# A change to a kernel

A Trainium2 kernel in raw Bass. Each change is traced through the code before it is run; then its result is given, and at the end why.

## The inputs

From the reference program:

~~~python
D_MODEL = 1024
BATCH = 1
SEQ = 512
DEPTH = 2
DEC_BATCH = 8
DEC_SEQ = 1
PAST_LEN = 2048
PAGE_SIZE = 128
N_A_LAYERS = DEPTH // 2
N_B_LAYERS = DEPTH - N_A_LAYERS
H_A = 4
DK_A = D_MODEL // 2 // H_A
DV_A = D_MODEL // H_A
QK_A = H_A * DK_A
VW_A = H_A * DV_A
GATE_RANK = 16
GATE_TAU = 16.0
GLA_CHUNK = 32
IN_A = 2 * QK_A + 2 * VW_A + GATE_RANK
H_B = 8
DH_B = D_MODEL // (2 * H_B)
DV_B = 2 * DH_B
KW_B = H_B * 2 * DH_B
VW_B = H_B * DV_B
Q_BLOCK = 128
N_EXPERTS = 16
N_GROUPS = 4
EXPERTS_PER_GROUP = N_EXPERTS // N_GROUPS
TOP_K = 2
D_FF_EXPERT = D_MODEL // 2
DEEPNORM_ALPHA = (2.0 * DEPTH) ** 0.25
DEEPNORM_BETA = (8.0 * DEPTH) ** -0.25
LN_EPS = 1e-5
RMS_EPS = 1e-6
NEG_BIG = -1e30
kernel_name = 'yoco_gla_diffattn_grouped_moe_step'
~~~

The reference program's inputs, by name, type and shape:

~~~text
x_prompt: float32 [1, 512, 1024]
x_sample: float32 [8, 1, 1024]
c_prompt: float32 [1, 1024]
c_sample: float32 [8, 1024]
state_gla: float32 [1, 8, 4, 128, 256]
cache_k: float32 [160, 128, 8, 128]
cache_v: float32 [160, 128, 8, 128]
page_table: int32 [8, 16]
w_ada: float32 [2, 1024, 6144]
b_ada: float32 [2, 6144]
ln_mix_g: float32 [2, 1024]
ln_mix_b: float32 [2, 1024]
ln_ffn_g: float32 [2, 1024]
ln_ffn_b: float32 [2, 1024]
w_in_a: float32 [1, 1024, 3088]
w_gate_up_a: float32 [1, 16, 512]
b_gate_a: float32 [1, 512]
gn_a: float32 [1, 256]
w_o_a: float32 [1, 1024, 1024]
w_ada_kv: float32 [1024, 2048]
b_ada_kv: float32 [2048]
w_kv: float32 [1024, 2048]
w_q_b: float32 [1, 1024, 1024]
lam_q1: float32 [1, 64]
lam_k1: float32 [1, 64]
lam_q2: float32 [1, 64]
lam_k2: float32 [1, 64]
subln_b: float32 [1, 128]
w_o_b: float32 [1, 1024, 1024]
w_router: float32 [1024, 16]
b_router: float32 [16]
w_exp_gate: float32 [2, 16, 1024, 512]
w_exp_up: float32 [2, 16, 1024, 512]
w_exp_down: float32 [2, 16, 512, 1024]
~~~

## The kernel

This version passes the check below. Parts that the changes do not touch are left out, as marked.

~~~python
import math
from contextlib import ExitStack, nullcontext
import numpy as np
import concourse.bass as bass
from concourse import mybir
F32 = mybir.dt.float32
I32 = mybir.dt.int32
ALU = mybir.AluOpType
ACT = mybir.ActivationFunctionType
AX = mybir.AxisListType
P = 128
D = 1024
KT = D // P
SEQ, NS = 512, 8
TOK = SEQ + NS
TILES = [(i, P) for i in range(SEQ // P)] + [(SEQ // P, NS)]
NTT = len(TILES)
PAST, PAGE = 2048, 128
PAGES = PAST // PAGE
HA, DKA, DVA, CH = 4, 128, 256, 32
HB, DHB, DVB = 8, 64, 128
# ... lines 22 to 27 left out
SLOT_TILES = (2 * TOK + NE * (P - 1)) // P
SLOTS = SLOT_TILES * P
MORE = SLOT_TILES - NE
# ... lines 31 to 34 left out
def m_semaphore(nc, name):
    s = nc.alloc_semaphore(name=name)
    held.append(s)
    return nullcontext(s)
# ... lines 39 to 47 left out
def allocate(nc, ctx):
    m = Mem()
    def sb(name, shape, dt=F32):
        return ctx.enter_context(nc.sbuf_tensor(name, shape, dt))
    m.x = sb("x_res", [P, NTT, D])
    m.xt = sb("xt", [P, KT, SEQ + 32])
    m.M = sb("arena_m", [P, 8 * D])
    m.mod = m.M[:, 0:6 * D].rearrange("p (s v n) -> p s v n", v=3, n=D)
    m.lnr = view(m.M, 6 * D, 2, D)
    m.ident = sb("ident", [P, P])
# ... lines 58 to 68 left out
    m.ct = view(m.small, 224, KT, 32)
    m.W = sb("arena_w", [P, 24576])
    m.R = sb("arena_r", [P, 9984])
    m.ps = [ctx.enter_context(nc.psum_tensor(f"ps{i}", [P, 512], F32)) for i in range(8)]
    m.psd = lambda n: m.ps[n]
    m.modD = nc.dram_tensor("mod_rows", (NVEC, NS + 1, D), F32).ap()
    m.xmD = nc.dram_tensor("xm_rows", (TOK, D), F32).ap()
# ... lines 76 to 80 left out
def view(t, off, *shape):
    n = int(np.prod(shape))
    v = t[:, off:off + n]
    if len(shape) == 2:
        return v.rearrange("p (a b) -> p a b", b=shape[1])
    if len(shape) == 3:
        return v.rearrange("p (a b c) -> p a b c", b=shape[1], c=shape[2])
    return v
def wait(eng, sem, value):
    if not isinstance(value, int) or value > 0:
        eng.wait_ge(sem, value)
def first_chunks(nc, ctx, m, name, src):
    m.wr = [view(m.W, u * 4096, KT, 512) for u in range(2)]
    return [(m.wr[c], src.rearrange("(p k) n -> p k n", k=KT)[:, :, c * 512:(c + 1) * 512],
             ctx.enter_context(m_semaphore(nc, f"{name}_w_in{c}"))) for c in range(2)]
def stage_constants(nc, ctx, m):
    s_z = ctx.enter_context(m_semaphore(nc, "const_filled"))
    s_id = ctx.enter_context(m_semaphore(nc, "ident_ok"))
    with nc.Block() as block:
        @block.gpsimd
        def _(g):
            nc.gpsimd.memset(m.ident[:, :], 0.0).then_inc(s_z, 1)
            nc.gpsimd.memset(m.ones[:, :], 1.0)
            nc.gpsimd.memset(m.mv[:, :, :], 1.0)
            nc.gpsimd.memset(m.xt[:, :, TOK:SEQ + 32], 0.0)
            g.wait_ge(s_z, 1)
            nc.gpsimd.affine_select(out=m.ident[:, :], in_=m.ident[:, :], compare_op=ALU.not_equal, fill=1.0,
                                    base=0, pattern=[[-1, P]], channel_multiplier=1).then_inc(s_id, 1)
        @block.vector
        def _(v):
            v.wait_ge(s_id, 1)
            nc.vector.tensor_reduce(out=m.fold[:, :], in_=m.ident[:, :].rearrange("p (g r) -> p r g", r=32), axis=AX.X, op=ALU.add)
def sample_parts(nc, m, bank, lhs, w):
    for k in range(KT):
        g = k % 4
        last = nc.tensor.matmul(bank[32 * g:32 * g + 32, :], lhs[:, k, :], w[:, k, :], start=(k < 4), stop=(k >= 4),
                                tile_position=(0, 32 * g))
# ... lines 118 to 120 left out
class Ada:
    COLS = 4 * 512
    STEPS = KT // 2
    def __init__(self, nc, ctx, m, a, name, groups, bufs, bias, rows, banks):
        sem = lambda n: ctx.enter_context(m_semaphore(nc, f"{name}_ada_{n}"))
        self.nc, self.m, self.groups = nc, m, groups
        self.bufs = [view(b, 0, 2, self.COLS) for b in bufs]
        self.bias, self.rows, self.banks = bias, rows, banks
        self.w_in = [sem(f"w_in{u}") for u in range(len(bufs))]
        self.b_in, self.used, self.mm, self.ev = (sem(n) for n in ("b_in", "used", "mm", "ev"))
        self.stored = [sem(f"stored{u}") for u in range(len(rows))]
# ... lines 132 to 137 left out
    def load(self, sp, s):
        n, q, u = s // self.STEPS, s % self.STEPS, s % len(self.bufs)
        if q == 0:
            wait(sp, self.mm, n)
            sp.dma_start(self.bias, self.src[n][1].unsqueeze(0)).then_inc(self.b_in, 16)
        wait(sp, self.used, s - len(self.bufs) + 1)
        sp.dma_start(self.bufs[u], self.src[n][0][:, 2 * q:2 * q + 2, :]).then_inc(self.w_in[u], 16)
    def product(self, pe, s):
        n, q, u = s // self.STEPS, s % self.STEPS, s % len(self.bufs)
        bank = self.banks[n % len(self.banks)]
        pe.wait_ge(self.w_in[u], 16 * (s // len(self.bufs) + 1))
        if q == 0:
            wait(pe, self.ev, n - len(self.banks) + 1)
            pe.wait_ge(self.b_in, 16 * n + 16)
            for g in range(4):
                self.nc.tensor.matmul(bank[32 * g:32 * g + 32, :], self.m.ones[0:1, 0:32], self.bias[:, 512 * g:512 * g + 512],
                                      start=True, stop=False, tile_position=(0, 32 * g))
        for k in range(2):
            for g in range(4):
                last = self.nc.tensor.matmul(bank[32 * g:32 * g + 32, :], self.m.ct[:, 2 * q + k, :],
                                             self.bufs[u][:, k, 512 * g:512 * g + 512], start=False,
                                             stop=(q == self.STEPS - 1 and k == 1), tile_position=(0, 32 * g))
        last.then_inc(self.used, 1)
        if q == self.STEPS - 1:
            pe.wait_ge(self.used, s + 1)
            pe.nop().then_inc(self.mm, 1)
    def evacuate(self, eng, copy, n):
        u = n % len(self.rows)
        eng.wait_ge(self.mm, n + 1)
        wait(eng, self.stored[u], 64 * (n // len(self.rows)))
        copy(self.rows[u], self.banks[n % len(self.banks)][:, :]).then_inc(self.ev, 1)
    def store(self, eng, n):
        eng.wait_ge(self.ev, n + 1)
        for g in range(4):
            eng.dma_start(self.m.modD[self.groups[n] + g // 2, :, (g % 2) * 512:(g % 2 + 1) * 512],
                          self.rows[n % len(self.rows)][32 * g:32 * g + NS + 1, :]).then_inc(self.stored[n % len(self.rows)], 16)
    def finish(self, eng):
        for u in range(len(self.rows)):
            wait(eng, self.stored[u], 64 * ((len(self.groups) + len(self.rows) - 1 - u) // len(self.rows)))
# ... lines 177 to 194 stand in the diff
        def _(pe):
            pe.wait_ge(c_in, 32)
            for k in range(KT):
                last = nc.tensor.transpose(m.ps[0][:, k * 16:k * 16 + NS + 1],
                                           crow.rearrange("b (p k) -> b k p", k=KT)[:, k, :],
# ... lines 200 to 218 stand in the diff
def stage_modulate(nc, ctx, m, name, vec, nvec, have=0, x_in=None, keep_rows=False, ahead=()):
    sem = lambda n: ctx.enter_context(m_semaphore(nc, f"{name}_{n}"))
    mod_in, gate_in, xm_ok, tr, cp = (sem(n) for n in ("mod_in", "gate_in", "xm_ok", "transposed", "copied"))
    rows_out = [sem(f"rows_out{u}") for u in range(2)]
    xm = [m.R[:, u * D:(u + 1) * D] for u in range(2)]
    with nc.Block() as block:
        @block.sync
        def _(sp):
            if not have:
                modulation_rows(sp, m, vec, 0, 2, mod_in)
            if have < nvec == 3:
                modulation_rows(sp, m, vec, 2, 3, gate_in)
            for buf, src, loaded in ahead:
                sp.dma_start(buf, src).then_inc(loaded, 16)
            if keep_rows:
                for i, r in TILES:
                    sp.wait_ge(xm_ok, i + 1)
                    sp.dma_start(m.xmD[i * P:i * P + r, :], xm[i % 2][0:r, :]).then_inc(rows_out[i % 2], 16)
                for u in range(2):
                    sp.wait_ge(rows_out[u], 16 * ((NTT + 1 - u) // 2))
            if have < nvec == 3:
                sp.wait_ge(gate_in, 32)
        @block.vector
        def _(v):
            if not have:
                v.wait_ge(mod_in, 32)
            if x_in is not None:
                v.wait_ge(x_in, 32)
            for i, r in TILES:
                kind = i // (NTT - 1)
# ... lines 249 to 257 left out
        def _(pe):
            for i, r in TILES:
# ... lines 260 to 262 left out
                for k in range(KT):
                    last = nc.tensor.transpose(m.ps[4 * (i % 2) + k // 4][:, (k % 4) * P:(k % 4) * P + r],
                                               xm[i % 2][0:r, :].rearrange("t (p k) -> t k p", k=KT)[:, k, :],
                                               m.ident[0:r, 0:r])
                last.then_inc(tr, 1)
        @block.scalar
        def _(s):
            for i, r in TILES:
                s.wait_ge(tr, i + 1)
                for n in range(2):
                    last = nc.scalar.copy(m.xt[:, 4 * n:4 * n + 4, i * P:i * P + r],
                                          m.ps[4 * (i % 2) + n][:, :].rearrange("p (k t) -> p k t", t=P)[:, :, 0:r])
                last.then_inc(cp, 1)
def stage_gla_project(nc, ctx, m, a, ahead):
    sem = lambda n: ctx.enter_context(m_semaphore(nc, f"glap_{n}"))
# ... lines 278 to 282 left out
    m.v = view(m.W, 8192, NTT, D)
    m.r = view(m.W, 13312, NTT, D)
    m.q = view(m.W, 18432, HA, TOK)
    m.k = view(m.W, 18432 + HA * TOK, HA, TOK)
    m.g = m.R[:, 0:HA * TOK]
    m.gp, m.gs = view(m.R, 0, SEQ // P, HA, P), view(m.R, HA * SEQ, HA, NS)
    t1 = m.R[:, HA * TOK:2 * HA * TOK]
    wgd = view(m.R, 2 * HA * TOK, KT, 16)
    wgu = m.R[0:16, 2 * HA * TOK + 128:2 * HA * TOK + 640]
    gd = m.R[0:16, 2 * HA * TOK + 640:2 * HA * TOK + 640 + TOK]
    bg = m.small[:, 0:HA]
    w_src = a["w_in_a"][0].rearrange("(p k) n -> p k n", k=KT)
    ada = Ada(nc, ctx, m, a, "glap", [2, 4, 12, 6], [m.M[:, u * 4096:(u + 1) * 4096] for u in range(2)], m.R[0:1, 7680:7680 + Ada.COLS],
              [m.R[:, 6656 + 512 * u:7168 + 512 * u] for u in range(2)], [m.ps[6], m.ps[7], m.ps[2], m.ps[3]])
    with nc.Block() as block:
        @block.sync
        def _(sp):
            ada_next = {2: range(0, 5), 3: range(5, 9), 4: range(9, 13), 5: range(13, 16)}
            for c in range(1, 6):
                if c >= 2:
                    for step in ada_next[c]:
                        ada.load(sp, step)
# ... lines 305 to 315 left out
        def _(pe):
            for c in range(2):
                pe.wait_ge(w_in[c], 16)
                for h in range(HA):
# ... lines 320 to 322 left out
                    for k in range(KT):
                        w = m.wr[c][:, k, h * P:(h + 1) * P]
                        nc.tensor.matmul(m.ps[n % 2][:, :], w, m.xt[:, k, 0:SEQ], start=(k == 0), stop=(k == KT - 1))
                        last = nc.tensor.matmul(m.ps[2 + n % 2][:, 0:NS], w, m.xt[:, k, SEQ:TOK],
                                                start=(k == 0), stop=(k == KT - 1))
                    last.then_inc(qk_mm, 1)
                    ada.product(pe, n)
            pe.wait_ge(g_in, 48)
            pe.wait_ge(qk_ev, 2 * HA)
            for k in range(KT):
                nc.tensor.matmul(m.ps[0][0:16, :], wgd[:, k, :], m.xt[:, k, 0:SEQ], start=(k == 0), stop=(k == KT - 1))
                last = nc.tensor.matmul(m.ps[1][0:16, 0:NS], wgd[:, k, :], m.xt[:, k, SEQ:TOK],
# ... lines 335 to 337 left out
            for h in range(HA):
                if h >= 1:
                    pe.wait_ge(z_ev, h)
                nc.tensor.matmul(m.ps[2][:, :], wgu[:, h * P:(h + 1) * P], gd[:, 0:SEQ], start=True, stop=True)
                nc.tensor.matmul(m.ps[3][:, 0:NS], wgu[:, h * P:(h + 1) * P], gd[:, SEQ:TOK],
                                 start=True, stop=True).then_inc(z_mm, 1)
            for c in range(4):
                pe.wait_ge(w_in[c % 2], 16 * (c // 2 + 2))
                wait(pe, sh_cp, c)
                sample_parts(nc, m, m.ps[0], m.xt[:, :, SEQ:SEQ + 32], m.wr[c % 2]).then_inc(sh_mm, 1)
                for i in range(NTT - 1):
                    n = c * (NTT - 1) + i
                    wait(pe, *((v_ev, n - 3) if n - 4 < 2 * (NTT - 1) else (r_ev, n - 3 - 2 * (NTT - 1))))
                    if n == 2:
                        pe.wait_ge(ada.ev, 2)
                        pe.wait_ge(z_ev, HA)
                    for k in range(KT):
                        last = nc.tensor.matmul(m.ps[4 + n % 4][:, :], m.xt[:, k, i * P:(i + 1) * P],
                                                m.wr[c % 2][:, k, :], start=(k == 0), stop=(k == KT - 1))
                    last.then_inc(vr_mm, 1)
                    if n >= 2 and n < 10:
                        ada.product(pe, 2 * HA + n - 2)
# ... lines 360 to 363 left out
        def _(s):
            for n in range(2 * HA):
                s.wait_ge(qk_mm, n + 1)
                dst = (m.q, m.k)[n // HA]
                scale = DKA ** -0.5 if n < HA else 1.0
                nc.scalar.activation(dst[:, n % HA, 0:SEQ], m.ps[n % 2][:, :], ACT.Copy, scale=scale)
                nc.scalar.activation(dst[:, n % HA, SEQ:TOK], m.ps[2 + n % 2][:, 0:NS], ACT.Copy,
                                     scale=scale).then_inc(qk_ev, 1)
                if n == HA:
                    ada.store(s, 0)
            ada.store(s, 1)
# ... lines 375 to 377 left out
            nc.scalar.activation(t1, t1, ACT.Exp, scale=-1.0).then_inc(ex, 1)
            s.wait_ge(ex, 1)
            nc.scalar.activation(t1, t1, ACT.Ln, bias=1.0).then_inc(ln, 1)
            for c in range(4):
                s.wait_ge(sh_mm, c + 1)
                wait(s, sm_mm, c)
                nc.scalar.copy(shares, m.ps[0][:, :]).then_inc(sh_cp, 1)
# ... lines 385 to 392 left out
                if 1 <= c <= 2:
                    ada.store(s, 1 + c)
            ada.finish(s)
        @block.vector
        def _(v):
            for n in range(2):
                ada.evacuate(v, nc.vector.tensor_copy, n)
            v.wait_ge(gd_mm, 1)
            nc.vector.tensor_copy(gd[:, 0:SEQ], m.ps[0][0:16, :])
            nc.vector.tensor_copy(gd[:, SEQ:TOK], m.ps[1][0:16, 0:NS]).then_inc(gd_ev, 1)
# ... lines 403 to 406 left out
            for c in range(2):
# ... lines 408 to 411 left out
                if c == 1:
                    ada.evacuate(v, nc.vector.tensor_copy, 2)
# ... lines 414 to 419 left out
                    ada.evacuate(v, nc.vector.tensor_copy, 3)
def stage_gla_prompt(nc, ctx, m, a):
    sem = lambda n: ctx.enter_context(m_semaphore(nc, f"gla_{n}"))
    fill_ok, tab_ok, zero_ok = sem("fill_ok"), sem("tab_ok"), sem("zero_ok")
    dif_ok, exp_ok, fac_ok, kl_tr, kl_ok, at_mm, at_ok, ds_mm, s_ok, o_mm, o_ev, s_out = (
        sem(n) for n in ("dif_ok", "exp_ok", "fac_ok", "kl_tr", "kl_ok", "at_mm", "at_ok", "ds_mm", "s_ok", "o_mm",
                         "o_ev", "s_out"))
    y_fill = sem("y_fill")
    NSUB = P // CH
    NTL = SEQ // P
    off = [HA * TOK]
    def take(*shape):
        v = view(m.R, off[0], *shape)
# ... lines 433 to 438 left out
    S = [view(m.W, u * D, HA, DVA) for u in range(2)]
    QM, KM, L1, L2, QE, KL = ([view(m.W, 2 * D + (6 * u + j) * 512, HA, P) for u in range(2)] for j in range(6))
# ... lines 441 to 448 left out
    with nc.Block() as block:
# ... lines 450 to 458 left out
        def _(v):
# ... lines 460 to 480 left out
            def products(i):
# ... lines 482 to 490 left out
                for n, y in enumerate((k, q)):
                    half = halves(L2[u])[:, :, n, :]
                    V.tensor_tensor(half, halves(y)[:, :, n, :], half, ALU.mult)
# ... lines 494 to 530 left out
        def _(s):
            def exponents(i):
# ... lines 533 to 538 left out
                nc.scalar.activation(KM[u], dmid[u], ACT.Exp, scale=-1.0)
# ... lines 540 to 543 left out
            def key_rows(i):
                s.wait_ge(kl_tr, i + 1)
                wait(s, ds_mm, i - 1)
                nc.scalar.copy(kls[i % 2], kl_ps[i % 2]).then_inc(kl_ok, 1)
            def output(i):
                s.wait_ge(o_mm, i + 1)
                for n in range(2):
                    last = nc.scalar.copy(m.v[:, i, n * 512:(n + 1) * 512], m.ps[6 + n][:, :])
# ... lines 552 to 565 left out
        def _(pe):
            def factors(i):
# ... lines 568 to 570 left out
                for h in range(HA):
                    last = nc.tensor.transpose(kl_ps[u][:, h, :], KL[u][:, h, :], m.ident[:, :])
                last.then_inc(kl_tr, 1)
                wait(pe, at_ok, i - 1)
                for h in range(HA):
                    for c in range(NSUB):
                        r = slice(c * CH, (c + 1) * CH)
                        nc.tensor.matmul(at_ps[u][r, h, r], KM[u][:, h, r], QM[u][:, h, r], start=True, stop=True,
                                         tile_position=(0, c * CH))
                    for c in range(0, NSUB, 2):
                        s_, t_ = slice(c * CH, (c + 1) * CH), slice((c + 1) * CH, (c + 2) * CH)
                        nc.tensor.matmul(at_ps[u][s_, h, t_], L1[u][:, h, s_], L1[u][:, h, t_], start=True, stop=True,
                                         tile_position=(0, c * CH))
                for h in range(HA):
                    last = nc.tensor.matmul(at_ps[u][0:P // 2, h, P // 2:P], L2[u][:, h, 0:P // 2], L2[u][:, h, P // 2:P],
                                            start=True, stop=True, tile_position=(0, 0))
# ... lines 587 to 621 left out
def stage_gla_sample(nc, ctx, m, a):
    sem = lambda n: ctx.enter_context(m_semaphore(nc, f"glas_{n}"))
# ... lines 624 to 626 left out
    st = view(m.W, 0, NS * HA, DVA)
    off = HA * TOK
    eg = view(m.R, off, HA, NS)
    qsel = view(m.R, off + 32, HA, NS * NS)
# ... lines 631 to 633 left out
    with nc.Block() as block:
# ... lines 635 to 654 left out
        def _(v):
            nc.vector.memset(qsel, 0.0)
            v.drain()
            nc.vector.tensor_copy(qsel[:, :, 0:NS * NS:NS + 1], m.q[:, :, SEQ:TOK]).then_inc(qs_ok, 1)
            v.wait_ge(eg_ok, 1)
            for b in range(NS):
# ... lines 661 to 665 left out
                for h in range(HA):
                    last = nc.vector.scalar_tensor_tensor(
                        out=st[:, b * HA + h, :], in0=m.ps[2 * (b % 2) + h // 2][:, (h % 2) * DVA:(h % 2 + 1) * DVA],
                        scalar=m.k[:, h, SEQ + b:SEQ + b + 1], in1=st[:, b * HA + h, :], op0=ALU.mult, op1=ALU.add)
# ... lines 670 to 674 left out
        def _(pe):
# ... lines 676 to 685 left out
            for b in range(NS):
# ... lines 687 to 689 left out
                for h in range(HA):
                    last = nc.tensor.matmul(m.ps[4 + h][32 * h:32 * h + NS, 0:DVA], qsel[:, h, b * NS:(b + 1) * NS],
                                            st[:, b * HA + h, :], start=(b == 0), stop=(b == NS - 1),
                                            tile_position=(0, 32 * h))
            last.then_inc(o_mm, 1)
def stage_mix_output(nc, ctx, m, name, groups, gain, gate_r, factor, w_o, ln_rows, gate_vec, next_vec):
    sem = lambda n: ctx.enter_context(m_semaphore(nc, f"{name}_{n}"))
    gn_in, w_in, eps_ok, sq_ok, sd_ok, row_ok, tr, cp, mm, ev, sh_mm, sh_cp = (sem(n) for n in
        ("gn_in", "w_in", "eps_ok", "sq_ok", "sd_ok", "row_ok", "tr", "cp", "mm", "ev", "sh_mm", "sh_cp"))
# ... lines 699 to 704 left out
    w = view(m.W, 0, KT, D)
    order = [TILES[-1]] + TILES[:-1]
    ln = LayerNorm(nc, ctx, m, name)
    with nc.Block() as block:
# ... lines 709 to 723 left out
        def _(s):
            def transposed(s, n):
                i, r = order[n]
                s.wait_ge(tr, n + 1)
                for c in range(2):
                    last = nc.scalar.copy(m.xt[:, 4 * c:4 * c + 4, i * P:i * P + r],
# ... lines 730 to 732 left out
            for n, (i, r) in enumerate(order):
                s.wait_ge(sq_ok, n + 1)
                nc.scalar.activation(ss[0:r, i, :], ss[0:r, i, :], ACT.Sqrt, scale=1.0 / width, bias=m.small[0:r, 500:501]).then_inc(sd_ok, 1)
# ... lines 736 to 739 left out
                if n == 2:
                    s.wait_ge(sh_mm, 1)
                    for c in range(2):
                        last = nc.scalar.copy(shares[c], m.ps[4 + c][:, :])
# ... lines 744 to 749 left out
        def _(v):
# ... lines 751 to 779 left out
            for n, (i, r) in enumerate(order):
                v.wait_ge(mm, n + 1)
                banks = (6, 7) if n == 0 else (4, 5) if n % 2 else (6, 7)
                ln.mixed(v, i, r, [m.ps[b] for b in banks]).then_inc(ev, 1)
                ln.stats(v, i, r)
                if n:
                    ln.shift(v, *order[n - 1])
            ln.shift(v, *order[-1])
        @block.tensor
        def _(pe):
            def transpose(n):
                i, r = order[n]
                pe.wait_ge(row_ok, n + 1)
                wait(pe, cp, n - 1)
                for k in range(KT):
                    last = nc.tensor.transpose(m.ps[2 * (n % 2) + k // 4][:, (k % 4) * P:(k % 4) * P + r],
                                               m.v[0:r, i, :].rearrange("t (p k) -> t k p", k=KT)[:, k, :],
                                               m.ident[0:r, 0:r])
                last.then_inc(tr, 1)
            def project(n):
                i, r = order[n]
                pe.wait_ge(cp, n + 1)
                wait(pe, ev, n - 1)
                for c in range(2):
                    for k in range(KT):
                        last = nc.tensor.matmul(m.ps[(4 if n % 2 else 6) + c][0:r, :], m.xt[:, k, i * P:i * P + r],
# ... lines 806 to 811 left out
            for n in range(2):
                last = sample_parts(nc, m, m.ps[4 + n], m.xt[:, :, SEQ:SEQ + 32], w[:, :, n * 512:(n + 1) * 512])
# ... lines 814 to 823 left out
class LayerNorm:
    def __init__(self, nc, ctx, m, name):
        sem = lambda n: ctx.enter_context(m_semaphore(nc, f"{name}_ln_{n}"))
        self.nc, self.m = nc, m
        self.var_ok, self.sd_ok, self.bias_ok, self.scaled = (sem(n) for n in ("var_ok", "sd_ok", "bias_ok", "scaled"))
        self.gained, self.done = sem("gained"), sem("done")
# ... lines 830 to 853 left out
    def shift(self, v, i, r):
        nc, m = self.nc, self.m
        self.scales += 1
        v.wait_ge(self.scaled, self.scales)
        nc.vector.tensor_tensor(m.x[0:r, i, :], m.x[0:r, i, :], m.lnr[0:r, 0, :], ALU.mult).then_inc(self.gained, 1)
    def offset(self, g, i, r):
# ... lines 860 to 862 left out
        nc.gpsimd.tensor_tensor(m.x[0:r, i, :], m.x[0:r, i, :], m.lnr[0:r, 1, :], ALU.add).then_inc(self.done, 1)
    def scalar(self, s, i, r):
# ... lines 865 to 867 left out
        nc.scalar.activation(m.rs[0:r, 0, i:i + 1], m.mv[0:r, i, 1:2], ACT.Sqrt, bias=m.small[0:r, 501:502]).then_inc(self.sd_ok, 1)
        s.wait_ge(self.bias_ok, self.sds)
        nc.scalar.activation(m.x[0:r, i, :], m.x[0:r, i, :], ACT.Identity, scale=m.rs[0:r, 0, i:i + 1],
                             bias=m.rs[0:r, 1, i:i + 1]).then_inc(self.scaled, 1)
def expert_weights(nc, ctx, m, l, a):
    return [(n, [view(m.W, (2 * j + u) * 4096, k, 4096 // k) for u in range(2)], a[f"w_exp_{n}"][l],
             [ctx.enter_context(m_semaphore(nc, f"moe{l}_{n}_in{u}")) for u in range(2)], k)
            for j, (n, k) in enumerate((("gate", KT), ("up", KT), ("down", FF // P)))]
def load_expert(sp, m, weights, tile, u, free=None):
# ... lines 877 to 882 left out
def stage_route(nc, ctx, m, l, a, weights):
    sem = lambda n: ctx.enter_context(m_semaphore(nc, f"route{l}_{n}"))
    w_in, ln_in, tab, mm, ev, sel_ok, rk_mm, hot_ok, idx_mm, tri_ok = (sem(n) for n in
        ("w_in", "ln_in", "tab", "mm", "ev", "sel_ok", "rk_mm", "hot_ok", "idx_mm", "tri_ok"))
    ex_ok, wz_ok, sh_mm, sh_cp = (sem(n) for n in ("ex_ok", "wz_ok", "sh_mm", "sh_cp"))
    off = [2 * D]
    def take(*shape):
        v = view(m.R, off[0], *shape)
# ... lines 891 to 894 left out
    before = take(NTT + 1, NE)
# ... lines 896 to 914 left out
    with nc.Block() as block:
# ... lines 916 to 970 left out
        def _(s):
            s.wait_ge(sh_mm, 1)
            nc.scalar.copy(shares[:, 0:SEQ], m.ps[0][:, :]).then_inc(sh_cp, 1)
            s.wait_ge(ev, 1)
            nc.scalar.activation(E, L, ACT.Exp).then_inc(ex_ok, 1)
        @block.vector
        def _(v):
# ... lines 978 to 988 left out
            V.tensor_copy(shares[:, SEQ:SEQ + 32], m.ps[1][:, 0:32]).then_inc(sh_cp, 1)
# ... lines 990 to 998 left out
            V.tensor_tensor(L, L, bc(A1), ALU.subtract).then_inc(ev, 1)
# ... lines 1000 to 1078 left out
            half = MORE // 2
# ... lines 1080 to 1102 left out
def stage_experts(nc, ctx, m, l, weights):
    sem = lambda n: ctx.enter_context(m_semaphore(nc, f"moe{l}_{n}"))
    x_in, y_out = ([sem(f"{n}{u}") for u in range(2)] for n in ("x_in", "y_out"))
    x_tr, x_cp, gu_mm, zeroed, e_ok, h_ok, h_tr, h_cp, d_mm, y_v, y_s = (sem(n) for n in
# ... lines 1107 to 1130 left out
    with nc.Block() as block:
# ... lines 1132 to 1142 left out
        def _(g):
            def step(i, u, t):
                if t is None or t >= 2:
                    g.wait_ge(x_tr, 2 * i + u - 1)
                nc.gpsimd.tensor_copy(ixc[u], m.idx[:, bass.ds(2 * i + u, 1)])
                g.drain()
                g.indirect_dma_start(out=xg[u], out_offset=None, in_=m.xmD,
                                     in_offset=bass.IndirectOffsetOnAxis(ap=ixc[u], axis=0)).then_inc(x_in[u], 16)
# ... lines 1151 to 1154 left out
        def _(pe):
            def x_transpose(i, u, first):
                pe.wait_ge(x_in[u], 16 * i + 16)
                if not first:
                    pe.wait_ge(x_cp, 2 * i + u)
# ... lines 1160 to 1162 left out
                last.then_inc(x_tr, 1)
# ... lines 1164 to 1170 left out
            def both_halves(done, full, product):
                product(0).then_inc(done, 1)
                with pe.If_ne(full.val, 0):
                    product(1).then_inc(done, 1)
                with pe.Else():
                    pe.nop().then_inc(done, 1)
            def is_full(tile):
                return pe.value_load(m.full[0:1, tile], min_val=0, max_val=1)
            def down(u, n, wd_value, full):
# ... lines 1180 to 1183 left out
                def product(a):
                    for k in range(FT):
                        for c in range(2):
                            at = 64 * (a if c == 0 else 1 - a)
                            last = nc.tensor.matmul(psy[c][at:at + 64, :], ht[u][:, k, 64 * (1 - a):64 * (2 - a)],
                                                    wd[u][:, k, c * 512:(c + 1) * 512],
                                                    start=(k == 0), stop=(k == FT - 1), tile_position=(0, at))
                    return last
                both_halves(d_mm, full, product)
            def step(i, u, t):
                n = 2 * i + u
                full = is_full(bass.ds(n, 1))
                pe.wait_ge(x_cp, n + 1)
# ... lines 1197 to 1200 left out
                def product(a):
                    for k in range(KT):
                        for ps, w, at in ((psg, wg, 64 * a), (psu, wu, 64 * (1 - a))):
                            last = nc.tensor.matmul(ps[at:at + 64, :], xgt[u][:, k, 64 * a:64 * (a + 1)], w[u][:, k, :],
                                                    start=(k == 0), stop=(k == KT - 1), tile_position=(0, at))
                    return last
# ... lines 1207 to 1221 left out
        def _(s):
            def x_copy(u, n):
                s.wait_ge(x_tr, n + 1)
                wait(s, gu_mm, 2 * n - 2)
                for c in range(2):
                    last = nc.scalar.copy(xgt[u][:, 4 * c:4 * c + 4, :], pst[c][:, :].rearrange("p (k t) -> p k t", t=P))
                last.then_inc(x_cp, 1)
            def h_copy(u, n):
                s.wait_ge(h_tr, n + 1)
                wait(s, d_mm, 2 * n - 2)
                nc.scalar.copy(ht[u], psh[:, :].rearrange("p (k t) -> p k t", t=P)).then_inc(h_cp, 1)
            def y_store(u, n, done):
                s.wait_ge(d_mm, 2 * n + 2)
                wait(s, y_out[u], done)
                nc.scalar.copy(ys[u][0:64, 512:1024], psy[1][64:128, :])
                nc.scalar.copy(ys[u][64:128, 512:1024], psy[1][0:64, :]).then_inc(y_s, 1)
# ... lines 1238 to 1240 left out
            def step(i, u, t):
# ... lines 1242 to 1249 left out
                if t != LAST:
                    x_copy(1 - u, n + 1)
                if t != 0:
                    y_store(1 - u, n - 1, 16 * (i + u - 1))
            x_copy(0, 0)
# ... lines 1255 to 1258 left out
        def _(v):
# ... lines 1260 to 1263 left out
            def y_copy(u, n, done):
                v.wait_ge(d_mm, 2 * n + 2)
                wait(v, y_out[u], done)
# ... lines 1267 to 1277 left out
def stage_combine(nc, ctx, m, l, a, stores=None, next_vec=None, ada_groups=()):
    sem = lambda n: ctx.enter_context(m_semaphore(nc, f"comb{l}_{n}"))
# ... lines 1280 to 1284 left out
    ada = ada_groups and Ada(nc, ctx, m, a, f"comb{l}", ada_groups, [m.W[:, u * 4096:(u + 1) * 4096] for u in range(4)],
                             m.R[0:1, 7 * D:9 * D], [m.R[:, 4 * D + 512 * u:4 * D + 512 * (u + 1)] for u in range(2)],
                             [m.ps[0], m.ps[1]])
    with nc.Block() as block:
        @block.tensor
        def _(pe):
            for step in range(len(ada_groups) * Ada.STEPS):
                ada.product(pe, step)
        @block.gpsimd
        def _(g):
            for i, r in TILES:
# ... lines 1296 to 1301 left out
                if i >= 3:
                    ln.offset(g, *TILES[i - 3])
            for i, r in TILES[-3:]:
                ln.offset(g, i, r)
        @block.vector
        def _(v):
            nc.vector.memset(m.small[:, 501:502], LN_EPS).then_inc(w_ok, 1)
            for i, r in TILES:
# ... lines 1310 to 1316 left out
                if i:
                    ln.shift(v, *TILES[i - 1])
            ln.shift(v, *TILES[-1])
        @block.scalar
        def _(s):
            def weigh(i, r):
                s.wait_ge(y_in[i % 2], 32 * (i // 2 + 1))
                y1 = y[i % 2][0]
                nc.scalar.activation(y1[0:r, :], y1[0:r, :], ACT.Copy, scale=m.wts[0:r, 0, i:i + 1]).then_inc(y1_ok, 1)
            s.wait_ge(w_ok, 1)
            weigh(*TILES[0])
            for i, r in TILES:
                if i + 1 < NTT:
                    weigh(*TILES[i + 1])
                ln.scalar(s, i, r)
            for n in range(len(ada_groups)):
                ada.evacuate(s, nc.scalar.copy, n)
                ada.store(s, n)
            if ada_groups:
                ada.finish(s)
        @block.sync
        def _(sp):
            for step in range(len(ada_groups) * Ada.STEPS):
                ada.load(sp, step)
# ... lines 1341 to 1343 left out
            if stores is not None:
                for i, r in TILES:
                    sp.wait_ge(ln.done, i + 1)
# ... lines 1347 to 1350 left out
def stage_shared_kv(nc, ctx, m, a, ahead, next_vec):
    sem = lambda n: ctx.enter_context(m_semaphore(nc, f"kv_{n}"))
    w_in = [loaded for _, _, loaded in ahead]
    mm, ev, out, mod_in = sem("mm"), sem("ev"), sem("stored"), sem("next_mod_in")
    sh_mm, sh_cp, sm_mm, sm_ev = (sem(n) for n in ("sh_mm", "sh_cp", "sm_mm", "sm_ev"))
    shares = m.R[:, 6144:6656]
    m.kk = view(m.W, 13312, NTT, D)
    m.vv = view(m.W, 18432, NTT, D)
    w_src = a["w_kv"].rearrange("(p k) n -> p k n", k=KT)
    with nc.Block() as block:
        @block.sync
        def _(sp):
# ... lines 1363 to 1366 left out
            for j, (t, name) in enumerate(((m.kk, "k"), (m.vv, "v"))):
                sp.wait_ge(ev, 2 * (NTT - 1) * (j + 1))
# ... lines 1369 to 1375 left out
        def _(pe):
            for c in range(4):
                pe.wait_ge(w_in[c % 2], 16 * (c // 2 + 1))
                wait(pe, sh_cp, c)
                sample_parts(nc, m, m.ps[0], m.xt[:, :, SEQ:SEQ + 32], m.wr[c % 2]).then_inc(sh_mm, 1)
                for i in range(NTT - 1):
                    n = c * (NTT - 1) + i
                    wait(pe, ev, n - 3)
                    for k in range(KT):
                        last = nc.tensor.matmul(m.ps[4 + n % 4][:, :], m.xt[:, k, i * P:(i + 1) * P],
# ... lines 1386 to 1391 left out
        def _(s):
            for c in range(4):
                s.wait_ge(sh_mm, c + 1)
                wait(s, sm_mm, c)
                nc.scalar.copy(shares, m.ps[0][:, :]).then_inc(sh_cp, 1)
                s.wait_ge(sm_mm, c + 1)
                nc.scalar.copy((m.kk, m.vv)[c // 2][0:NS, NTT - 1, (c % 2) * 512:(c % 2 + 1) * 512],
                               m.ps[1][0:NS, :]).then_inc(sm_ev, 1)
        @block.vector
        def _(v):
            for c in range(4):
                for i in range(NTT - 1):
                    n = c * (NTT - 1) + i
                    v.wait_ge(mm, n + 1)
                    nc.vector.tensor_copy((m.kk, m.vv)[c // 2][:, i, (c % 2) * 512:(c % 2 + 1) * 512],
                                          m.ps[4 + n % 4][:, :]).then_inc(ev, 1)
def stage_queries(nc, ctx, m, a, ahead):
    sem = lambda n: ctx.enter_context(m_semaphore(nc, f"q_{n}"))
    w_in = [loaded for _, _, loaded in ahead]
    mm, ev, smm, sev, qs_out, l_in, l_sum, l_exp, l_row, l_mm, tab0, tab1, tab2, tab3 = (sem(n) for n in
        ("mm", "ev", "smm", "sev", "qs_out", "l_in", "l_sum", "l_exp", "l_row", "l_mm", "tab0", "tab1", "tab2", "tab3"))
    m.qt = view(m.R, 0, HB, SEQ)
# ... lines 1414 to 1416 left out
    C, CP, GRP, NP = 2 * HB, 32, 4, PAGES + 1
    m.sample_at = 23552
    nd = m.W[:, m.sample_at + 580:m.sample_at + 580 + PAGES]
    m.bt = view(m.W, m.sample_at + NP * C, NP, C)
    m.lw = view(m.W, m.sample_at + 600, GRP, CP)
# ... lines 1422 to 1434 left out
    with nc.Block() as block:
# ... lines 1436 to 1445 left out
        def _(g):
            nc.gpsimd.iota(m.dist, pattern=[[1, SEQ]], base=P - SEQ, channel_multiplier=-1,
                           allow_small_or_imprecise_dtypes=True).then_inc(tab0, 1)
            g.wait_ge(tab0, 1)
            nc.gpsimd.affine_select(out=m.dist, in_=m.dist, compare_op=ALU.is_ge, fill=NEG, base=SEQ - P,
                                    pattern=[[-1, SEQ]], channel_multiplier=1).then_inc(tab1, 1)
# ... lines 1452 to 1475 left out
        def _(pe):
            for c in range(2):
                pe.wait_ge(w_in[c], 16)
                for j in range(4):
                    n = 4 * c + j
                    wait(pe, ev, n - 1)
                    for k in range(KT):
                        last = nc.tensor.matmul(m.ps[n % 2][:, :], m.wr[c][:, k, j * P:(j + 1) * P], m.xt[:, k, 0:SEQ],
# ... lines 1484 to 1486 left out
                sample_parts(nc, m, m.ps[5], m.xt[:, :, SEQ:SEQ + 32], m.wr[c]).then_inc(sh_mm, 1)
# ... lines 1488 to 1492 left out
        def _(s):
            for n in range(HB):
                s.wait_ge(mm, n + 1)
                nc.scalar.activation(m.qt[:, n, :], m.ps[n % 2][:, :], ACT.Copy, scale=DHB ** -0.5).then_inc(ev, 1)
            for c in range(2):
                s.wait_ge(smm, c + 1)
                nc.scalar.activation(qs[:, c * 512:(c + 1) * 512], m.ps[2 + c][0:NS, :], ACT.Copy,
                                     scale=DHB ** -0.5).then_inc(sev, 1)
# ... lines 1501 to 1530 left out
def stage_attention(nc, ctx, m, a):
    sem = lambda n: ctx.enter_context(m_semaphore(nc, f"at_{n}"))
# ... lines 1533 to 1544 left out
    NQ = SEQ // P
    C, CP = 2 * HB, 32
    NP = PAGES + 1
    base = 4608
    khr = view(m.R, base, NQ, P)
# ... lines 1550 to 1560 left out
    xtf = m.xt[:, :, :].rearrange("p k t -> p (k t)")
# ... lines 1562 to 1564 left out
    NV, NPOOL = NP - len(g_pages), len(g_pages)
# ... lines 1566 to 1568 left out
    S, BT, lw = view(m.W, o1, NP, C), m.bt, m.lw
# ... lines 1570 to 1574 left out
    PR = view(m.R, base + 1536, NP, CP)
# ... lines 1576 to 1579 left out
    def seqs(eng, body):
        body(0)
        body(1)
        with eng.Fori(2, NS - 1) as b:
            body(b)
        body(NS - 1)
    with nc.Block() as block:
# ... lines 1587 to 1645 left out
        def _(pe):
            def k_transpose(h):
                pe.wait_ge(kr_ok, h + 1)
                wait(pe, kt_ok, h)
                for j in range(NQ):
                    last = nc.tensor.transpose(KT_B[:, j * P:(j + 1) * P], khr[:, j, :], m.ident[:, :])
                last.then_inc(k_tr, 1)
            def finish(u, i, h):
                pe.wait_ge(c_ok, u + 1)
                wait(pe, c_cp, u)
                for j in range(i + 1):
                    last = nc.tensor.transpose(CT_B[:, j * P:(j + 1) * P], SP[i % 2][0][:, j * P:(j + 1) * P], m.ident[:, :])
                last.then_inc(c_tr, 1)
                pe.wait_ge(c_cp, u + 1)
                wait(pe, o_ev, u)
                for j in range(i + 1):
                    last = nc.tensor.matmul(O_B[:, (i % 2) * DVB:(i % 2 + 1) * DVB], ct[i % 2][:, j * P:(j + 1) * P],
                                            m.vv[:, j, bass.ds(h * DVB, DVB)], start=(j == 0), stop=(j == i))
                last.then_inc(o_mm, 1)
            def values(b, p):
                half = p % 2
# ... lines 1667 to 1669 left out
                bufs = vp[2 * half:2 * half + 2]
# ... lines 1671 to 1674 left out
                elif isinstance(b, int) and b == NS - 1 and p >= 2:
                    pe.wait_ge(v_in[half], 32 * (VG // 2 * b + 2))
                else:
                    pe.wait_ge(v_in[half], 32 * (VG // 2 * b + p // 2 + 1))
                for n in range(2):
                    c = slice(n * 512, (n + 1) * 512)
                    for j in (2 * p, 2 * p + 1):
                        g = j % GRP
                        last = nc.tensor.matmul(PSO[n][g * CP:(g + 1) * CP, :], PR[:, j, :], bufs[j % 2][:, c],
                                                start=(j < GRP), stop=(j >= PAGES - GRP and g > 0), tile_position=(0, g * CP))
                if p == VG - 1:
                    pe.wait_ge(vn_in, 16 * b + 16)
                    for n in range(2):
                        last = nc.tensor.matmul(PSO[n][0:CP, :], PR[:, PAGES, :], vn[:, n * 512:(n + 1) * 512],
                                                start=False, stop=True, tile_position=(0, 0))
# ... lines 1690 to 1696 left out
            def softmax(b):
                pe.wait_ge(mx_ok, b + 1)
                nc.tensor.transpose(MISC[0:C, 0:P], m1, m.ident[:, :]).then_inc(mx_tr, 1)
# ... lines 1700 to 1703 left out
            def body(b):
                st = isinstance(b, int)
                for i in range(NQ):
# ... lines 1707 to 1721 left out
                    if i:
                        finish(u - 1, i - 1, b)
# ... lines 1724 to 1728 left out
                finish(NQ * b + NQ - 1, NQ - 1, b)
# ... lines 1730 to 1737 left out
        def _(s):
            def stage(h):
                wait(s, k_tr, h)
                nc.scalar.copy(khr, m.kk[:, 0:NQ, bass.ds(h * P, P)]).then_inc(kr_ok, 1)
            def q_copy(h):
                wait(s, sc_mm, NQ * h)
                nc.scalar.copy(qh, m.qt[:, bass.ds(h, 1), :].rearrange("p a t -> p (a t)"))
            def k_copy(h):
                s.wait_ge(k_tr, h + 1)
                nc.scalar.copy(kth, KT_B[:, :]).then_inc(kt_ok, 1)
            def c_copy(u, i):
                s.wait_ge(c_tr, u + 1)
                wait(s, o_mm, u - 1)
                nc.scalar.copy(ct[i % 2][:, 0:(i + 1) * P], CT_B[:, 0:(i + 1) * P]).then_inc(c_cp, 1)
            def row_out(b):
                s.wait_ge(or_mm, b + 1)
                wait(s, o_out, 16 * b)
                for n in range(2):
                    last = nc.scalar.copy(orow[:, n * 512:(n + 1) * 512], SC_B[n][0:1, :])
# ... lines 1757 to 1759 left out
            def body(b):
                st = isinstance(b, int)
                for i in range(NQ):
# ... lines 1763 to 1766 left out
                    for j in range(2):
                        x = SP[i % 2][j][:, 0:(i + 1) * P]
                        last = nc.scalar.activation(x, x, ACT.Exp, bias=mx[i % 2][:, j:j + 1], accum_out=ls[i % 2][:, j:j + 1])
# ... lines 1770 to 1789 left out
        def _(v):
# ... lines 1791 to 1805 left out
            def unit(b, i):
# ... lines 1807 to 1810 left out
                for j in range(2):
                    V.scalar_tensor_tensor(out=SP[i % 2][j][:, 0:w], in0=m.dist[:, SEQ - w:SEQ], scalar=m.slope[:, bass.ds(b, 1)],
# ... lines 1813 to 1824 left out
            def sum_page(b, j):
# ... lines 1826 to 1829 left out
                else:
                    v.wait_ge(dp_ok, NV * b + j // 4 + 1)
# ... lines 1832 to 1841 left out
            def body(b):
# ... lines 1843 to 1865 left out
                v.wait_ge(mx_tr, b + 1)
                V.tensor_reduce(out=mr, in_=MISC[0:C, 0:P], axis=AX.X, op=ALU.max)
                v.drain()
                V.tensor_scalar(dg, m.ident[0:C, 0:C], mr, None, ALU.mult).then_inc(mr_ok, 1)
                keep(NQ * b + NQ - 2, NQ - 2, b)
                v.wait_ge(mb_mm, b + 1)
                V.tensor_tensor(S, S, MISC[:, P:P + C].unsqueeze(1).to_broadcast([P, NP, C]), ALU.subtract).then_inc(sh_ok, 1)
                if not (st and b == 0):
                    fold(b - 1)
                v.wait_ge(e_ok, b + 1)
                V.tensor_reduce(out=lsum, in_=PR[:, :, 0:C].rearrange("p j c -> p c j"), axis=AX.X, op=ALU.add)
                v.drain()
                V.tensor_copy(lw[:, :, 0:C], lsum.unsqueeze(1).to_broadcast([P, GRP, C])).then_inc(l_ok, 1)
                v.wait_ge(l_mm, b + 1)
                V.reciprocal(cf, MISC[:, 160:161])
                v.drain()
                V.tensor_tensor(cf, cf, m.coef, ALU.mult)
                v.drain()
            seqs(v, body)
            keep(HB * NQ - 1, NQ - 1, HB - 1)
            fold(NS - 1)
            v.drain()
            V.memset(m.xt[:, :, TOK:SEQ + 32], 0.0)
OUTS = [("y_prompt", (1, SEQ, D)), ("y_sample", (NS, 1, D)), ("s_prompt", (1, 1, HA, DKA, DVA)),
        ("s_sample", (1, NS, HA, DKA, DVA)), ("k_prompt", (1, SEQ // PAGE, PAGE, HB, 2 * DHB)),
        ("v_prompt", (1, SEQ // PAGE, PAGE, HB, DVB)), ("k_sample", (NS, 1, HB, 2 * DHB)),
        ("v_sample", (NS, 1, HB, DVB))]
def build(nc, a):
    held.clear()
    with ExitStack() as ctx:
# ... lines 1896 to 1904 stand in the diff
        stage_mix_output(nc, ctx, m, "glao", HA, a["gn_a"][0], True, 1.0, a["w_o_a"][0],
                         (a["ln_mix_g"][0], a["ln_mix_b"][0]), 2, 3)
        free_semaphores(nc)
        stage_modulate(nc, ctx, m, "ffn0", 3, 3, have=2, keep_rows=True)
        weights = expert_weights(nc, ctx, m, 0, a)
        stage_route(nc, ctx, m, 0, a, weights)
        stage_experts(nc, ctx, m, 0, weights)
        stage_combine(nc, ctx, m, 0, a, next_vec=12, ada_groups=(8, 10))
        free_semaphores(nc)
        w_first = first_chunks(nc, ctx, m, "kv", a["w_kv"])
        stage_modulate(nc, ctx, m, "kvm", 12, 2, have=2, ahead=w_first)
        stage_shared_kv(nc, ctx, m, a, w_first, 6)
        w_first = first_chunks(nc, ctx, m, "q", a["w_q_b"][0])
        stage_modulate(nc, ctx, m, "mix1", 6, 3, have=3, ahead=w_first)
        stage_queries(nc, ctx, m, a, w_first)
        stage_attention(nc, ctx, m, a)
        free_semaphores(nc)
        stage_mix_output(nc, ctx, m, "diffo", HB, a["subln_b"][0], False, 1.0 - LAM_INIT, a["w_o_b"][0],
                         (a["ln_mix_g"][1], a["ln_mix_b"][1]), None, 9)
        stage_modulate(nc, ctx, m, "ffn1", 9, 3, have=2, keep_rows=True)
        weights = expert_weights(nc, ctx, m, 1, a)
        stage_route(nc, ctx, m, 1, a, weights)
        stage_experts(nc, ctx, m, 1, weights)
        stage_combine(nc, ctx, m, 1, a, stores=(a["y_prompt"], a["y_sample"]))
def kernel(**inputs):
    import numpy as _np
    import concourse.bacc as _bacc
    from concourse import mybir as _mybir
    from concourse.bass_utils import run_bass_kernel_spmd as _run
    nc = _bacc.Bacc("TRN2", target_bir_lowering=False, num_devices=1)
# ... lines 1935 to 1944 left out
~~~

## The check

Each version is built for the chip and then run in the instruction-level simulator with its race detector on. The run must end, and the outputs must be finite and agree with the reference within bounds. A version can fail by a data race, a semaphore race, a deadlock, NaN or inf, wrong values, a read of memory that it has not written, or a refusal by the build. The simulator fills memory that was never written with NaN and refuses most reads of bytes that still belong to an earlier tile. The race detector takes semaphore waits and drains, with what follows from them, as order. Queue order serves between TensorE's matmuls and transposes, except in the row-tile case below; on another engine it does not order a compute instruction's write after an earlier compute instruction's read, whatever the distance. It also counts as data races, when nothing orders them, two engines on one PSUM bank and 32-partition quadrant, reads included; two matmuls from different row tiles of one tiling mode into one bank and quadrant; and two Pool instructions in which different Q7 cores both read or both write the same 16 partitions, the cores being counted from each operand's start partition. A wait on an engine's compute instruction covers its earlier compute instructions. Most reads of SBUF or PSUM bytes last written under another tensor's name are refused, padding included.

## Change 1, to the kernel above

~~~diff
--- before.py
+++ after.py
@@ -177,18 +177,26 @@
 def stage_ada(nc, ctx, m, a, load_x, ahead):
     sem = lambda n: ctx.enter_context(m_semaphore(nc, n))
     c_in, ct_ps, ct_ok, zeroed = sem("c_in"), sem("ct_ps"), sem("ct_ok"), sem("ct_zeroed")
+    x_in, x_tr, x_cp, vec_mm, vec_ok, vec1_ok = (sem(n) for n in ("x_in", "x_tr", "x_cp", "vec_mm", "vec_ok", "vec1_ok"))
     crow = m.R[0:NS + 1, 0:D]
     ada = Ada(nc, ctx, m, a, "mix0", [0], [m.W[:, (2 + u) * 4096:(3 + u) * 4096] for u in range(4)], m.R[0:1, D:3 * D],
               [m.R[:, 3 * D:3 * D + 512]], [m.ps[1]])
+    rows = ada.rows[0]
+    NV = 2 * (NS + 1)
+    vec_ps = m.ps[0][:, 0:KT * NV].rearrange("p (k n) -> p k n", n=NV)
+    vec = view(m.R, 4 * D, KT, NV)
+    half = Ada.STEPS // 2
     with nc.Block() as block:
         @block.sync
         def _(sp):
             sp.dma_start(crow[0:NS, :], a["c_sample"]).then_inc(c_in, 16)
             sp.dma_start(m.R[NS:NS + 1, 0:D], a["c_prompt"]).then_inc(c_in, 16)
-            for q in range(Ada.STEPS):
+            for q in range(half):
                 ada.load(sp, q)
-            sp.dma_start(m.x[:, 0:NTT - 1, :], load_x[0].rearrange("b (i p) n -> p (b i) n", p=P)).then_inc(load_x[2], 16)
-            sp.dma_start(m.x[0:NS, NTT - 1, :], load_x[1].rearrange("b s n -> (b s) n")).then_inc(load_x[2], 16)
+            sp.dma_start(m.x[:, 0:NTT - 1, :], load_x[0].rearrange("b (i p) n -> p (b i) n", p=P)).then_inc(x_in, 16)
+            sp.dma_start(m.x[0:NS, NTT - 1, :], load_x[1].rearrange("b s n -> (b s) n")).then_inc(x_in, 16)
+            for q in range(half, Ada.STEPS):
+                ada.load(sp, q)
             for buf, src, loaded in ahead:
                 sp.dma_start(buf, src).then_inc(loaded, 16)
         @block.tensor
@@ -200,19 +208,62 @@
                                            m.ident[0:NS + 1, 0:NS + 1])
             last.then_inc(ct_ps, 1)
             pe.wait_ge(ct_ok, 1)
-            for q in range(Ada.STEPS):
+            for q in range(half):
                 ada.product(pe, q)
+            pe.wait_ge(x_in, 32)
+            for i, r in TILES:
+                wait(pe, x_cp, 2 * (i - 2))
+                for k in range(KT):
+                    last = nc.tensor.transpose(m.ps[2 + 2 * (i % 3) + k // 4][:, (k % 4) * P:(k % 4) * P + r],
+                                               m.x[0:r, i, :].rearrange("t (p k) -> t k p", k=KT)[:, k, :], m.ident[0:r, 0:r])
+                last.then_inc(x_tr, 1)
+            for q in range(half, Ada.STEPS):
+                ada.product(pe, q)
+            pe.wait_ge(ada.ev, 1)
+            columns = rows.rearrange("p (j k) -> p k j", k=KT)
+            picks = m.ident[:, :].rearrange("p (v h r) -> p h v r", v=2, h=2)
+            for k in range(KT):
+                for h in range(2):
+                    last = nc.tensor.matmul(vec_ps[64 * h:64 * h + 64, k, :].rearrange("p (v b) -> p v b", v=2), columns[:, k, :],
+                                            picks[:, h, :, 0:NS + 1], start=True, stop=True, tile_position=(0, 64 * h))
+            last.then_inc(vec_mm, 1)
+        def x_copy(eng, copy, i, r, c):
+            eng.wait_ge(x_tr, i + 1)
+            copy(m.xt[:, 4 * c:4 * c + 4, i * P:i * P + r],
+                 m.ps[2 + 2 * (i % 3) + c][:, :].rearrange("p (k t) -> p k t", t=P)[:, :, 0:r]).then_inc(x_cp, 1)
+        shift = lambda k: vec[:, k, NS:NS + 1]
+        scale = lambda k: vec[:, k, NV - 1:NV]
         @block.vector
         def _(v):
             nc.vector.memset(m.ct, 0.0).then_inc(zeroed, 1)
             v.wait_ge(zeroed, 1)
             v.wait_ge(ct_ps, 1)
             nc.vector.tensor_copy(m.ct[:, :, 0:NS + 1], m.ps[0][:, 0:16 * KT].rearrange("p (k c) -> p k c", c=16)[:, :, 0:NS + 1]).then_inc(ct_ok, 1)
+            for i, r in TILES:
+                x_copy(v, nc.vector.tensor_copy, i, r, 1)
+            v.wait_ge(vec_mm, 1)
+            nc.vector.tensor_scalar(vec[:, :, NS + 1:NV], vec_ps[:, :, NS + 1:NV], 1.0, None, ALU.add).then_inc(vec1_ok, 1)
+            v.wait_ge(vec_ok, 1)
+            v.wait_ge(vec1_ok, 1)
+            v.wait_ge(x_cp, 2 * NTT)
+            for k in range(3, KT):
+                nc.vector.tensor_scalar(m.xt[:, k, 0:SEQ], m.xt[:, k, 0:SEQ], scale(k), shift(k), ALU.mult, ALU.add)
+            own = m.xt[:, :, SEQ:TOK]
+            nc.vector.tensor_tensor(own, own, vec[:, :, NS + 1:NV - 1], ALU.mult)
+            v.drain()
+            nc.vector.tensor_tensor(own, own, vec[:, :, 0:NS], ALU.add)
         @block.scalar
         def _(s):
+            for i, r in TILES:
+                x_copy(s, nc.scalar.copy, i, r, 0)
             ada.evacuate(s, nc.scalar.copy, 0)
-            ada.store(s, 0)
-            ada.finish(s)
+            s.wait_ge(vec_mm, 1)
+            nc.scalar.copy(vec[:, :, 0:NS + 1], vec_ps[:, :, 0:NS + 1]).then_inc(vec_ok, 1)
+            s.wait_ge(vec_ok, 1)
+            s.wait_ge(vec1_ok, 1)
+            s.wait_ge(x_cp, 2 * NTT)
+            for k in range(3):
+                nc.scalar.activation(m.xt[:, k, 0:SEQ], m.xt[:, k, 0:SEQ], ACT.Identity, scale=scale(k), bias=shift(k))
 def modulation_rows(sp, m, vec, v0, v1, done):
     sp.dma_start(m.mod[0:NS, 1, v0:v1, :], m.modD[vec + v0:vec + v1, 0:NS, :].rearrange("v b n -> b v n")).then_inc(done, 16)
     sp.dma_start(m.mod[:, 0, v0:v1, :], m.modD[vec + v0:vec + v1, NS, :].partition_broadcast(P)).then_inc(done, 16)
@@ -1896,9 +1947,7 @@
         m = allocate(nc, ctx)
         stage_constants(nc, ctx, m)
         w_first = first_chunks(nc, ctx, m, "glap", a["w_in_a"][0])
-        x_in = ctx.enter_context(m_semaphore(nc, "x_in"))
-        stage_ada(nc, ctx, m, a, (a["x_prompt"], a["x_sample"], x_in), w_first)
-        stage_modulate(nc, ctx, m, "mix0", 0, 2, x_in=x_in)
+        stage_ada(nc, ctx, m, a, (a["x_prompt"], a["x_sample"]), w_first)
         stage_gla_project(nc, ctx, m, a, w_first)
         stage_gla_prompt(nc, ctx, m, a)
         stage_gla_sample(nc, ctx, m, a)
~~~

### Trace

1. The hunks, in order.
 - Semaphores: `x_in, x_tr, x_cp, vec_mm, vec_ok, vec1_ok` are added.
 - Names: `rows` (R 3072..3583), `NV` = 18, `vec_ps` (144 columns of `ps[0]`), `vec` (R 4096..4239), `half` = 2.
 - Sync queue: the loads of `m.x` move between ada loads 1 and 2 and raise `x_in`.
 - Tensor queue: ada products 0 and 1, five tiles of x transposes into `ps[2]`..`ps[7]`, products 2 and 3, then 16 matmuls into `ps[0]`.
 - `x_copy`: vector and scalar each copy half of every tile into `m.xt`, both raising `x_cp`.
 - Vector and scalar tails: move `vec_ps` to `vec`, then modulate `m.xt` in place.
 - Scalar: `ada.store` and `ada.finish` are removed.
 - `build`: the outer `x_in` and the "mix0" `stage_modulate` are removed.

2. Ada loads. `STEPS` is 4 and there are 4 buffers, so the `used` wait value is s-3, at most 0, and the moved loads never block. The buffers lie at W 8192..24575 and `first_chunks` takes W 0..8191, so they are disjoint. `bias` is R 1024..3071, `crow` R 0..1023, `rows` ends at 3583 and `vec` starts at 4096. No overlap is found.

3. Does `x_in` cover both x loads? Two DMAs add 16 each and `pe.wait_ge(x_in, 32)` takes the total. The Trainium skill's DMA page warns about intermediate values of a shared semaphore; 32 is the full sum, so all of `m.x` has landed. Tile 4 reads rows 0..7 only, and those are what the second DMA writes.

4. Do the x transposes disturb the open accumulation of products 0 to 3? That accumulation is in `ps[1]`; the transposes use banks 2 + 2*(i%3) + k//4, which are 2..7. Clearing of written bits reaches one bank only, as the PSUM page states, so `ps[1]` keeps its partial sums.

5. Bank reuse by tiles. Tile 0 takes banks 2 and 3, tile 1 banks 4 and 5, tile 2 banks 6 and 7, tile 3 banks 2 and 3, tile 4 banks 4 and 5. The guard is `wait(pe, x_cp, 2 * (i - 2))`: no wait for i = 0, 1, 2, then 2 for i = 3 and 4 for i = 4. Tile 3 needs the vector copy of bank 3 and the scalar copy of bank 2, both from tile 0.

6. Which increments can make `x_cp` reach 2? `x_copy` ends with `.then_inc(x_cp, 1)` on either engine, after `eng.wait_ge(x_tr, i + 1)` and nothing else. Before the wait for i = 3, the tensor queue has issued the transposes whose completion brings `x_tr` to 3, without waiting on any copy. The vector queue may then run tiles 0, 1 and 2, adding 1 each, while the scalar queue is still on tile 0.
 - Schedule A: vector tile 0 plus scalar tile 0 gives 2, as intended.
 - Schedule B: vector tiles 0 and 1 give 2 with the scalar copy of `ps[2]` unfinished.
 - Schedule C: scalar tiles 0 and 1 give 2 with the vector copy of `ps[3]` unfinished.
 
 No wait ties the two copiers together inside the loop. So different increments can meet the wait, and in B the tile 3 transposes overwrite `ps[2]` under a scalar read.

7. The same for i = 4, value 4: the needed set is tiles 0 and 1 from both engines, but vector tiles 0, 1, 2 plus scalar tile 0 also make 4. Tile 3 cannot be copied before its own transposes, yet three vector increments are available by then. This wait is ambiguous too. The later `x_cp >= 2 * NTT` is 10, the full total, and has a single meaning.

8. Product completion and evacuation. At q = 3 the tensor queue waits `used >= 4`, then raises `mm`. The scalar queue copies `ps[1]` to `rows` and raises `ev`; `pe.wait_ge(ada.ev, 1)` orders the matmuls after it. All 128 partitions of `ps[1]` were written, with unused columns of `ct` zeroed, so `rows` holds finite numbers throughout. No cycle: the tensor queue needs at most 4 on `x_cp` before product 2.

9. Selection arithmetic. `picks[:, h, v, b]` is identity column 64v+32h+b, the ada row of group g = 2v+h. `columns[:, k, j]` is feature 8j+k of that 512 block. The output lands at partition 64h+j, and 8(64h+j)+k = 512h+8j+k, matching the x layout `(p k)`. Shift rows are n = 0..8, scale rows 9..17; `shift(k)` takes 8 and `scale(k)` 17, both the prompt row. Values are right.

10. Legality of those matmuls: 128 contraction rows, 64 stationary columns, outputs at partitions 0 and 64, `tile_position=(0, 64 * h)` matching, moving shape [128, 2, 9] against output [64, 2, 9]. All use row position 0, and each is one start/stop group, so bit clearing harms nothing. The earlier contents of `ps[0]` were read by the vector copy that raises `ct_ok`, which the tensor queue awaited.

11. Evacuating `vec_ps`. Vector: `v.wait_ge(vec_mm, 1)` then `tensor_scalar(... vec_ps[:, :, NS + 1:NV] ...)`. Scalar: `s.wait_ge(vec_mm, 1)` then `copy(... vec_ps[:, :, 0:NS + 1])`. Is anything between them? `vec_ok` and `vec1_ok` are awaited only after both reads. Both engines read all four quadrants of `ps[0]` with no order. The PSUM page says such a pair collides even on reads of disjoint columns, and the check counts it as a data race. This second fault stands by itself, later in the stage.

12. Final modulation. After 10 on `x_cp`, scalar owns k = 0..2 and vector k = 3..7 on columns 0..511. Columns 512..519 belong to vector alone, with a drain between multiply and add. Operands of `vec` are covered by `vec_ok` and `vec1_ok`. No further race appears.

13. Removed blocks. Rows 0 and 1 of `modD` are no longer stored; their printed reader was the removed modulate call, while later stages name vectors 2 and up. `ada.finish` guarded stores that no longer exist. The ahead loads are still awaited by `w_in` in the next stage.

14. Weighing. No build fault shows, and the arithmetic holds. Two ordering faults remain: the `x_cp` waits for tiles 3 and 4, which either engine's increments can satisfy, and the unordered two-engine read of `ps[0]`. Both come from the dependency structure rather than chance timing. The `x_cp` wait is met first in the stage, before the selection matmuls exist. The forecast is a semaphore race on `x_cp`, with a PSUM bank data race as the next likely report.

Verdict before the run: it fails with a semaphore race (chance of passing: 4 in 100).

### Result

The version failed with a semaphore race.

~~~text
SemaphoreRace: DVE (I-215) increments semaphore 110:x_cp from 2 to 3 and is not ordered after PE (I-152)'s wait for it >= 2, which can be met by Activation (I-238) (incremented it to 2) and also by this update: on hardware the wait may pass after either.
~~~

## Trying a fix

Step 6 found it: I-152 is the tile 3 wait for 2; Activation's I-238 reached 2, DVE's I-215 adds the third. Each copier needs its own count, with tile i awaiting i - 2 on both. The bank 0 reads of step 11 are ordered as well.

~~~diff
--- before.py
+++ after.py
@@ -178,5 +178,6 @@
     sem = lambda n: ctx.enter_context(m_semaphore(nc, n))
     c_in, ct_ps, ct_ok, zeroed = sem("c_in"), sem("ct_ps"), sem("ct_ok"), sem("ct_zeroed")
-    x_in, x_tr, x_cp, vec_mm, vec_ok, vec1_ok = (sem(n) for n in ("x_in", "x_tr", "x_cp", "vec_mm", "vec_ok", "vec1_ok"))
+    x_in, x_tr, vec_mm, vec_ok, vec1_ok = (sem(n) for n in ("x_in", "x_tr", "vec_mm", "vec_ok", "vec1_ok"))
+    x_cp = [sem(f"x_cp{c}") for c in range(2)]
     crow = m.R[0:NS + 1, 0:D]
     ada = Ada(nc, ctx, m, a, "mix0", [0], [m.W[:, (2 + u) * 4096:(3 + u) * 4096] for u in range(4)], m.R[0:1, D:3 * D],
@@ -213,5 +214,6 @@
             pe.wait_ge(x_in, 32)
             for i, r in TILES:
-                wait(pe, x_cp, 2 * (i - 2))
+                for c in range(2):
+                    wait(pe, x_cp[c], i - 2)
                 for k in range(KT):
                     last = nc.tensor.transpose(m.ps[2 + 2 * (i % 3) + k // 4][:, (k % 4) * P:(k % 4) * P + r],
@@ -231,5 +233,5 @@
             eng.wait_ge(x_tr, i + 1)
             copy(m.xt[:, 4 * c:4 * c + 4, i * P:i * P + r],
-                 m.ps[2 + 2 * (i % 3) + c][:, :].rearrange("p (k t) -> p k t", t=P)[:, :, 0:r]).then_inc(x_cp, 1)
+                 m.ps[2 + 2 * (i % 3) + c][:, :].rearrange("p (k t) -> p k t", t=P)[:, :, 0:r]).then_inc(x_cp[c], 1)
         shift = lambda k: vec[:, k, NS:NS + 1]
         scale = lambda k: vec[:, k, NV - 1:NV]
@@ -243,8 +245,9 @@
                 x_copy(v, nc.vector.tensor_copy, i, r, 1)
             v.wait_ge(vec_mm, 1)
+            v.wait_ge(vec_ok, 1)
             nc.vector.tensor_scalar(vec[:, :, NS + 1:NV], vec_ps[:, :, NS + 1:NV], 1.0, None, ALU.add).then_inc(vec1_ok, 1)
-            v.wait_ge(vec_ok, 1)
             v.wait_ge(vec1_ok, 1)
-            v.wait_ge(x_cp, 2 * NTT)
+            for c in range(2):
+                v.wait_ge(x_cp[c], NTT)
             for k in range(3, KT):
                 nc.vector.tensor_scalar(m.xt[:, k, 0:SEQ], m.xt[:, k, 0:SEQ], scale(k), shift(k), ALU.mult, ALU.add)
@@ -262,5 +265,5 @@
             s.wait_ge(vec_ok, 1)
             s.wait_ge(vec1_ok, 1)
-            s.wait_ge(x_cp, 2 * NTT)
+            s.wait_ge(x_cp[0], NTT)
             for k in range(3):
                 nc.scalar.activation(m.xt[:, k, 0:SEQ], m.xt[:, k, 0:SEQ], ACT.Identity, scale=scale(k), bias=shift(k))
~~~

Each count now has one engine behind it, so 1 means tile 0 and 2 means tiles 0 and 1, and later increments follow the counted ones. Vector reads bank 0 only after scalar's copy raises `vec_ok`; scalar awaits `vec1_ok` after that copy, so no cycle arises. Scalar's k = 0..2 come from its own copies. One more semaphore is held. What remains is a fault hidden behind these two, perhaps in the left-out lines; a pass is likely. Chance of passing: 86 in 100.

The patched version passed the check.

The run confirms that no report remains with both edits in place. The patch cures the semaphore fault, since each value of a counter now comes from one engine. The `ps[0]` reorder was never tested alone, so its need is not proven by a run; it gives up the overlap of the two `vec_ps` reads, on which step 11's fault rests. The patched version was not run on a chip.

## Why change 1 failed

The message names an increment that breaks this rule: an increment that a wait did not count, but that can help to meet it in place of one that it counted, races when it is ordered neither after that wait nor after the increments which the wait counted. Before the change, scalar alone copied each transposed tile in `stage_modulate` and raised `cp`, so a count had one meaning.

A run on a chip could go wrong: the tile 3 transposes write `ps[2]`, which scalar may still be reading. The PSUM page of the Trainium skill says such an overlap raises `PSUM_COLLISION` and colliding readers mostly get wrong data. That schedule was not run.

The trace in hindsight. The forecast before the first run was right, and step 6 decided it. Step 7's wait of 4 at i = 4 has the same weakness and the same cure, though the message does not name it.

Step 11's second fault, the unordered reads of `ps[0]` by vector and scalar, was not reported. The patched version lacks it: vector reads `vec_ps` only after `vec_ok`, which scalar's own read raises. Step 13's remark that `w_in` covers the ahead loads rests on left-out lines, where `stage_gla_project` likely sets that name; the fault does not depend on it.

To carry over. When more than one engine increments a semaphore and a wait takes an intermediate sum, check that every increment which the wait does not count is ordered after the wait or after the increments that it counts. Otherwise a faster engine's later increments can stand in for a slower one's. A counter per compute engine, raised by its compute instructions, is one cure, because that engine's later increments then follow its earlier ones.
